# Modulated FFN, gated linear attention, long convolution and FFN over 256 tokens

A Trainium2 kernel in raw Bass, and a series of changes to it. Each change is traced through the code, then its result is given.

The sync engine streams weight blocks, called units, through a ring of four `raw` slots; the scalar engine rounds each into `w_hi`, the vector engine writes the remainder to `w_lo`, and the tensor engine multiplies in three passes. `hi_done`, `lo_done` and `w_used` count units in order, so each wait on them is a unit number plus a constant; `raw_in` counts each slot's loads by 16. Beside this, the modulation weights `ada_w` pass through four `ada_raw` slots in halves of 16 row blocks `m`. Six halves are formed in the filter loop and twelve in the first FFN, where `ada_x` and `ada_c` count the vector and scalar engines' uses; the first FFN runs four two-stream trips, eight one-stream trips and nine without modulation. The mixing stage then loops over `PAIRS` of heads, and a second FFN and the output store end the kernel.

## The inputs

The reference program's inputs, by name, type and shape:

~~~text
x: float32 [1, 256, 2048]
c: float32 [1, 2048]
ctx: float32 [1, 256, 2048]
c_ctx: float32 [2048]
ada_w: float32 [1, 2048, 18432]
ada_b: float32 [1, 18432]
norm_ffn1: float32 [1, 2048]
ffn1_w1: float32 [1, 2048, 5632]
ffn1_w3: float32 [1, 2048, 5632]
ffn1_w2: float32 [1, 5632, 2048]
norm_mix: float32 [1, 2048]
w_in: float32 [1, 2048, 8192]
hg_lb_logits: float32 [2, 2, 1024]
hg_norm: float32 [1, 1024]
hy_conv_w: float32 [1, 3, 3072]
hy_conv_b: float32 [1, 3072]
filt_w1: float32 [1, 33, 64]
filt_b1: float32 [1, 64]
filt_w2: float32 [1, 64, 64]
filt_b2: float32 [1, 64]
filt_w3: float32 [1, 64, 64]
filt_b3: float32 [1, 64]
filt_freq: float32 [1, 64]
filt_w_out: float32 [1, 64, 4096]
hy_d: float32 [1, 2, 1024]
w_out: float32 [1, 2048, 2048]
norm_ffn2: float32 [1, 2048]
ffn2_w1: float32 [1, 2048, 5632]
ffn2_w3: float32 [1, 2048, 5632]
ffn2_w2: float32 [1, 5632, 2048]
final_norm: float32 [2048]
~~~

## The kernel

This version passes the check below. Parts that the changes do not touch are left out, as marked.

~~~python
from contextlib import ExitStack
import numpy as np
import concourse.bass as bass
from concourse import mybir
F32 = mybir.dt.float32
F32R = mybir.dt.float32r
I32 = mybir.dt.int32
ACT = mybir.ActivationFunctionType
ALU = mybir.AluOpType
P = 128
D = 2048
KB = D // P
SEQ = 256
CTX = 256
TB = SEQ // P
FF = 5632
CHUNK = 256
N_CHUNK = FF // CHUNK
N_MOD = 9
EPS = 1e-6
HEADS = 8
PAIRS = HEADS // 2
DK = 128
HG = HEADS * DK
HY = D - HG
GRID_W = 64
FILT_EMB = 33
FILT_ORDER = 64
LEVELS = 8
UNIT = 1024
RING = 4
KG = KB // 4
TWO_PI = 2.0 * np.pi
U_FFN1 = 0
U_CTX = U_FFN1 + 12 * N_CHUNK
U_HG = U_CTX + 12 * PAIRS
U_HY = U_HG + 20 * PAIRS
U_OUT = U_HY + 12 * PAIRS
U_FFN2 = U_OUT + 4 * (KB // 2)
U_END = U_FFN2 + 12 * N_CHUNK
ADA_FIRST = 3
HALF = 1024
ADA_FIRST_H = 2 * ADA_FIRST
ADA_BOTH = 4
ADA_LATENT = 8
FILT_STEPS = 4
ADA_BODY = 3 * KB
ADA_PE = (3, 6, 9, 12, 15)
ADA_EW = KB - len(ADA_PE)
T_COS, T_SIN, T_COSN, T_SINN, T_ITR, T_ITI = 0, 512, 1024, 1280, 1792, 2304
T_COLS = 2816
# ... lines 52 to 56 left out
    def blocks(m):
        return m.reshape(TB, P, m.shape[1]).transpose(1, 0, 2).reshape(P, -1)
# ... lines 59 to 86 left out
class Units:
    def __init__(self, base, it=0, per=0):
        self.base, self.it, self.per = base, it, per
    def slot(self, j):
        return j % RING
    def number(self, j):
        return self.it * self.per + (self.base + j) if self.per else self.base + j
    def loads(self, j):
        n = (self.base + j) // RING + 1
        return self.it * (self.per // RING) + n if self.per else n
def build(nc, i, out):
    with ExitStack() as life:
        def sem(name):
            return life.enter_context(nc.semaphore(name))
        def sb(name, shape, dt=F32, scope=life):
            return scope.enter_context(nc.sbuf_tensor(name, shape, dt))
# ... lines 103 to 231 left out
        bank = [life.enter_context(nc.psum_tensor(f"bank{n}", [P, 512], F32)) for n in range(8)]
        spec_dram = nc.dram_tensor("spec_spill", [2, P, 6, HY], F32, kind="Internal").ap()
# ... lines 234 to 273 left out
        def norm_sems(tag):
            return {n: sem(f"{tag}_{n}") for n in ("sq", "sum", "mean", "root", "rstd", "xn", "hi", "lo")}
        n1, nctx, nx, n2, nf = [norm_sems(t) for t in ("n1", "nc", "nx", "n2", "nf")]
        mod_done = sem("mod_done")
        def ffn_sems(tag):
            return {n: sem(f"{tag}_{n}") for n in ("silu", "gmul", "ghi", "glo", "bdone", "bfree")}
        fa, fb_ = ffn_sems("ffn1"), ffn_sems("ffn2")
        def chain_sems(tag, names):
            return {n: sem(f"{tag}_{n}") for n in names}
# ... lines 283 to 288 left out
        fin = chain_sems("fin", ("o", "tr", "ev", "dma"))
        def load_unit(sy, un, j, src):
            n = un.number(j)
            if not (isinstance(n, int) and n < RING):
                sy.wait_ge(lo_done, n - RING + 1)
            a = src.shape[1]
            sy.dma_start(raw[un.slot(j)][:].rearrange("p (a c) -> p a c", a=a), src).then_inc(raw_in[un.slot(j)], 16)
        def col_src(w, kg, c0):
            return w[kg * 4 * P:(kg + 1) * 4 * P, bass.ds(c0, 256)].rearrange("(k p) c -> p k c", p=P)
        def row_src(w, chunk, q):
            return w[bass.ds(chunk * CHUNK, CHUNK), q * 512:(q + 1) * 512].rearrange("(f p) c -> p f c", p=P)
        def round_unit(ac, un, j):
            ac.wait_ge(raw_in[un.slot(j)], un.loads(j) * 16)
            ac.wait_ge(w_used, un.number(j) + 1)
            nc.scalar.activation(w_hi[un.slot(j)][:], raw[un.slot(j)][:], ACT.Copy).then_inc(hi_done, 1)
        def rest_unit(ve, un, j):
            ve.wait_ge(hi_done, un.number(j) + 1)
            nc.vector.tensor_tensor(w_lo[un.slot(j)][:], raw[un.slot(j)][:], w_hi[un.slot(j)][:].bitcast(F32),
                                    ALU.subtract).then_inc(lo_done, 1)
        def used(un, j):
            return un.number(j) + 1 + RING
        AHEAD = 2
        def three_pass(o, slot, c0, hi, lo, start, stop):
            nc.tensor.matmul(o, w_hi[slot][:, c0:c0 + P], hi, start=start, stop=False, skip_group_check=True)
            nc.tensor.matmul(o, w_hi[slot][:, c0:c0 + P], lo, start=False, stop=False, skip_group_check=True)
            return nc.tensor.matmul(o, w_lo[slot][:, c0:c0 + P], hi, start=False, stop=stop, skip_group_check=True)
        def col_unit(pe, un, j, kg, outs2, hi, lo, shared):
            pe.wait_ge(lo_done, un.number(j) + 1)
            for k in range(4):
                kb = 4 * kg + k
                for b in range(2):
                    last = three_pass(outs2[b], un.slot(j), k * 256 + b * P, hi(kb), lo(kb),
                                      kb == 0 and (b == 0 or not shared), kb == KB - 1)
            last.then_inc(w_used, 1)
        def norm_act(ac, s, src, ntok):
            for kb in range(KB):
                if kb >= 2:
                    ac.wait_ge(s["sum"], kb - 1)
                for t, part in enumerate(src):
                    ins = nc.scalar.activation(sq[kb % 2][:, t * 256:(t + 1) * 256], part[:, kb, :], ACT.Square)
                ins.then_inc(s["sq"], 1)
            ac.wait_ge(s["mean"], 1)
            nc.scalar.activation(root[:, 0:ntok], bank[7][:, 0:ntok], ACT.Sqrt, bias=EPS).then_inc(s["root"], 1)
        def norm_dve(ve, s, ntok):
            for kb in range(KB):
                ve.wait_ge(s["sq"], kb + 1)
                if kb == 0:
                    nc.vector.tensor_copy(sq_sum[:, 0:ntok], sq[0][:, 0:ntok]).then_inc(s["sum"], 1)
                else:
                    ve.wait_ge(s["sum"], kb)
                    nc.vector.tensor_tensor(sq_sum[:, 0:ntok], sq_sum[:, 0:ntok], sq[kb % 2][:, 0:ntok],
                                            ALU.add).then_inc(s["sum"], 1)
            ve.wait_ge(s["root"], 1)
            nc.vector.reciprocal(rstd[:, 0:ntok], root[:, 0:ntok]).then_inc(s["rstd"], 1)
        def norm_pe(pe, s, ntok):
            pe.wait_ge(s["sum"], KB)
            nc.tensor.matmul(bank[7][:, 0:ntok], ones_d[:], sq_sum[:, 0:ntok], start=True, stop=True).then_inc(s["mean"], 1)
# ... lines 346 to 348 left out
            def scaled(kb):
                if kb >= 2:
                    ve.wait_ge(s["lo"], kb - 1)
                for t, part in enumerate(src):
                    ins = nc.vector.scalar_tensor_tensor(
                        out=xn[kb % 2][:, t * 256:(t + 1) * 256], in0=part[:, kb, :],
                        scalar=scale_a[:, which, kb, tcs[t]:tcs[t] + 1], in1=rstd[:, t * 256:(t + 1) * 256],
                        op0=ALU.mult, op1=ALU.mult)
                ins.then_inc(s["xn"], 1)
# ... lines 358 to 368 left out
        def modulate_act(ac, s, which, hi, tcs):
            shift = (0, 3, 6)[which]
            for kb in range(KB):
                ac.wait_ge(s["xn"], kb + 1)
                for t in range(len(tcs)):
                    ins = nc.scalar.activation(hi(t, kb), xn[kb % 2][:, t * 256:(t + 1) * 256], ACT.Identity,
                                               bias=mods[:, shift, kb, tcs[t]:tcs[t] + 1])
                ins.then_inc(s["hi"], 1)
# ... lines 377 to 379 left out
        n2["hi_ap"] = lambda t, kb: h2_hi[:, kb, :]
        def ffn_loops(eng, base, body, loops, before=lambda ada: None):
            start = 0
            for count, ada in loops:
                before(ada)
                with eng.Fori(0, count) as it:
                    body(Units(base + 8 + 12 * start, it, 12), it + start if start else it, ada, it)
                start += count
        F1_LOOPS = ((ADA_BOTH, 2), (ADA_LATENT, 1), (N_CHUNK - 1 - ADA_BOTH - ADA_LATENT, 0))
        F2_LOOPS = ((N_CHUNK - 1, 0),)
        def ffn_sync(sy, base, w1, w3, w2, loops):
            un = Units(base)
            for j in range(8):
                load_unit(sy, un, j, col_src(w1 if j < 4 else w3, j % 4, 0))
            def body(un, c, ada, it):
                for j in range(12):
                    if j < 8:
                        load_unit(sy, un, j, col_src(w1 if j < 4 else w3, j % 4, (c + 1) * CHUNK))
                    else:
                        load_unit(sy, un, j, row_src(w2, c, j - 8))
                    for m in ada_at(j - 3) if ada else ():
                        sy.wait_ge(ada_x, c * KB + (RING + ADA_FIRST_H * ADA_EW + m - 3))
                        if ada == 2:
                            sy.wait_ge(ada_c, c * KB + (RING + ADA_FIRST_H * ADA_EW + m - 3))
                        load_ada(sy, m, c + ADA_FIRST_H)
            def before(ada):
                if ada == 1:
                    sy.wait_ge(ada_c, RING + ADA_FIRST_H * ADA_EW + ADA_BOTH * KB)
            if len(loops) > 1:
                sy.wait_ge(ada_pe, 1 + ADA_FIRST_H)
            ffn_loops(sy, base, body, loops, before)
            un = Units(base + 8 + 12 * (N_CHUNK - 1))
            for j in range(4):
                load_unit(sy, un, j, row_src(w2, N_CHUNK - 1, j))
        ada_w = i["ada_w"][0]
        def ada_at(j):
            return range(2 * j, 2 * j + 2) if 0 <= j < 8 else ()
        def load_ada(sy, m, half):
            sy.dma_start(ada_raw[m % RING][:], ada_w[m % KB * P:(m % KB + 1) * P, bass.ds(half * HALF, HALF)]
                         ).then_inc(ada_in[m % RING], 16)
        def ada_landed(eng, m, first, it, per):
            eng.wait_ge(ada_in[m % RING], (it * (per // RING) + ((first + m) // RING + 1)) * 16)
        def ew_before(m):
            return sum(n % KB not in ADA_PE for n in range(m))
        def pe_before(m):
            return m - ew_before(m)
        def first_slot_free(sy, m, it):
            last = m - RING
            wrap = ADA_BODY if last < 0 else 0
            if (last + wrap) % KB in ADA_PE:
                value = pe_before(last + wrap + 1) - (pe_before(ADA_BODY) if wrap else 0)
                sy.wait_ge(ada_used, it * pe_before(ADA_BODY) + (RING + value))
            else:
                value = ew_before(last + wrap + 1) - (ew_before(ADA_BODY) if wrap else 0)
                sy.wait_ge(ada_x, it * ew_before(ADA_BODY) + (RING + value))
                sy.wait_ge(ada_c, it * ew_before(ADA_BODY) + (RING + value))
        def first_units(ms):
            return [m for m in ms if m % KB not in ADA_PE]
        def ada_vector(ve, m, x_done, half):
            kb = m % KB
            if kb == 0:
                ve.wait_ge(ada_pe, half + 1)
                nc.vector.tensor_scalar(ada_sum[0], ada_raw[m % RING][:], silu_c[:, kb, 0:1], None, ALU.mult
                                        ).then_inc(ada_x, 1)
            else:
                ve.wait_ge(ada_x, x_done)
                nc.vector.scalar_tensor_tensor(out=ada_sum[0], in0=ada_raw[m % RING][:], scalar=silu_c[:, kb, 0:1],
                                               in1=ada_sum[0], op0=ALU.mult, op1=ALU.add).then_inc(ada_x, 1)
        def ada_scalar(ac, m, n, added, half):
            kb = m % KB
            if kb == 0:
                ac.wait_ge(ada_pe, half + 1)
                dst = ada_sum[1]
            else:
                ac.wait_ge(ada_add, added)
                dst = ada_prod[n % 2][:]
            nc.scalar.activation(dst, ada_raw[m % RING][:], ACT.Copy, scale=silu_c[:, kb, 1:2]).then_inc(ada_c, 1)
        def ada_gpsimd(po, n, c_done, added):
            po.wait_ge(ada_c, c_done)
            po.wait_ge(ada_add, added)
            nc.gpsimd.tensor_tensor(ada_sum[1], ada_sum[1], ada_prod[n % 2][:], ALU.add).then_inc(ada_add, 1)
        def ada_total(pe, to, streams, fresh):
            for b in range(HALF // P):
                for t in range(streams):
                    ins = nc.tensor.matmul(bank[to][:, 2 * b + t:2 * b + t + 1], ada_sum[t][:, b * P:(b + 1) * P],
                                           ones_1[:, 0:1], start=fresh and b == 0 and t == 0, stop=True,
                                           skip_group_check=True)
            ins.then_inc(ada_pe, 1)
        mods_flat = mods[:].rearrange("p m k t -> p (m k) t")
        def ada_take(ve, half, to, streams):
            ve.wait_ge(ada_pe, half + 2)
            nc.vector.tensor_copy(mods_flat[:, bass.ds(half * 8, 8), 0:streams],
                                  bank[to][:, 0:16].rearrange("p (b t) -> p b t", t=2)[:, :, 0:streams]).then_inc(ada_out, 1)
        DOWN = {512: (4, 5, 6), 256: (4, 5, 6, 7)}
        def up_bank(b, ntok):
            return bank[b][:, 0:ntok] if ntok == 512 else bank[b // 2][:, b % 2 * 256:(b % 2 + 1) * 256]
        def ffn_pe(pe, s, base, hi, lo, g_hi, g_lo, ntok, loops):
            downs = DOWN[ntok]
            def out(b):
                return up_bank(b, ntok)
            def up(un, j, c):
                if c is not None and j in (0, 4):
                    pe.wait_ge(s["silu"] if j == 0 else s["gmul"], c * 2 + 2)
                b0 = 0 if j < 4 else 2
                col_unit(pe, un, j, j % 4, [out(b0), out(b0 + 1)], hi, lo, ntok == 256)
            def down(un, j, jj, c):
# ... lines 486 to 488 left out
                for q in range(4):
                    d = 4 * jj + q
                    before = d - len(downs) if d >= len(downs) else 15 - (15 - d) % len(downs) - KB
                    pe.wait_ge(s["bfree"], c * KB + (before + 1 + KB))
                    for f in range(2):
                        last = three_pass(bank[downs[d % len(downs)]][:, 0:ntok], un.slot(j), f * 512 + q * P,
# ... lines 495 to 497 left out
                    else:
                        last.then_inc(w_used, 1)
            un = Units(base)
            for j in range(8):
                up(un, j, None)
            def body(un, c, ada, it):
                for j in range(12):
                    if j < 8:
                        up(un, j, c)
                    else:
                        down(un, j, j - 8, c)
                    if ada and j == 10:
                        pe.wait_ge(ada_x, c * KB + (RING + ADA_FIRST_H * ADA_EW + KB))
                        if ada == 2:
                            pe.wait_ge(ada_add, c * (KB - 1) + (1 + ADA_FIRST_H * (ADA_EW - 1) + KB - 1))
                        pe.wait_ge(ada_out, c + (ADA_FIRST_H + 1))
                        ada_total(pe, 7, ada, True)
            ffn_loops(pe, base, body, loops)
            un = Units(base + 8 + 12 * (N_CHUNK - 1))
            for j in range(4):
                down(un, j, j, N_CHUNK - 1)
        def ffn_act(ac, s, base, sil, g, g_hi, ntok, loops):
            def silu(un, j, c):
                ac.wait_ge(w_used, used(un, j))
                for b in range(2):
                    if not (isinstance(c, int) and c == 0):
                        ac.wait_ge(s["gmul"], c * 2 + (b + 1 - 2))
                    nc.scalar.activation(sil[b][:], up_bank(b, ntok), ACT.Silu).then_inc(s["silu"], 1)
            def ghi(c):
                for b in range(2):
                    ac.wait_ge(s["gmul"], c * 2 + (b + 1))
                    nc.scalar.activation(g_hi[b][:], g[b][:], ACT.Copy).then_inc(s["ghi"], 1)
# ... lines 530 to 534 left out
            ghi(0)
            def body(un, c, ada, it):
                for j in range(12):
                    round_unit(ac, un, j + AHEAD)
                    for m in ada_at(j) if ada == 2 else ():
                        ada_landed(ac, m, ADA_FIRST_H * KB, c, KB)
                        added = 0 if m <= 1 else m - 2
                        ada_scalar(ac, m, m - 1, c * (KB - 1) + (1 + ADA_FIRST_H * (ADA_EW - 1) + added), c + ADA_FIRST_H)
                    if j == 3:
                        silu(un, j, c + 1)
                    if j == 11:
                        ac.wait_ge(w_used, used(un, j))
                        ghi(c + 1)
            ffn_loops(ac, base, body, loops)
            un = Units(base + 8 + 12 * (N_CHUNK - 1))
            for j in range(4):
                if un.number(j + AHEAD) < U_END:
                    round_unit(ac, un, j + AHEAD)
        def ffn_dve(ve, s, base, sil, g, g_hi, g_lo, ntok, res, gt, loops):
            ve.sem_inc(s["bfree"], KB)
            downs = DOWN[ntok]
            def gmul(un, j, c):
                ve.wait_ge(w_used, used(un, j))
                for b in range(2):
                    ve.wait_ge(s["silu"], c * 2 + (b + 1))
                    nc.vector.tensor_tensor(g[b][:], sil[b][:], up_bank(2 + b, ntok), ALU.mult).then_inc(s["gmul"], 1)
            def glo(c):
                for b in range(2):
                    ve.wait_ge(s["ghi"], c * 2 + (b + 1))
                    nc.vector.tensor_tensor(g_lo[b][:], g[b][:], g_hi[b][:].bitcast(F32), ALU.subtract).then_inc(s["glo"], 1)
            def add(un, j, jj, c):
                if jj == 0:
                    ve.wait_ge(s["bfree"], c * KB + KB)
                for q in range(4):
# ... lines 569 to 577 left out
                    ins.then_inc(s["bfree"], 1)
            un = Units(base)
            for j in range(8):
                rest_unit(ve, un, j + AHEAD)
            gmul(un, 7, 0)
            glo(0)
            def body(un, c, ada, it):
                for j in range(12):
                    rest_unit(ve, un, j + AHEAD)
                    if j == 7:
                        gmul(un, j, c + 1)
                    if j >= 8:
                        add(un, j, j - 8, c)
                    for m in ada_at(j) if ada else ():
                        ada_landed(ve, m, ADA_FIRST_H * KB, c, KB)
                        ada_vector(ve, m, c * KB + (RING + ADA_FIRST_H * ADA_EW + m), c + ADA_FIRST_H)
                if ada:
                    ada_take(ve, c + ADA_FIRST_H, 7, ada)
                glo(c + 1)
            ffn_loops(ve, base, body, loops)
            un = Units(base + 8 + 12 * (N_CHUNK - 1))
            for j in range(4):
                if un.number(j + AHEAD) < U_END:
                    rest_unit(ve, un, j + AHEAD)
                add(un, j, j, N_CHUNK - 1)
        def as_rows(ap, n):
            return ap.rearrange("(n p) -> n p", p=P) if len(ap.shape) == 1 else ap
        ROWS = [
            (0, 0, 128, i["ada_b"][0, 0:128 * P]),
            (1, 0, 16, i["ada_b"][0, 128 * P:144 * P]),
            (1, 16, 16, i["norm_ffn1"][0]), (1, 32, 16, i["norm_mix"][0]), (1, 48, 16, i["norm_ffn2"][0]),
            (1, 64, 16, i["final_norm"]), (1, 80, 8, i["hg_norm"][0]),
            (1, 88, 8, i["hg_lb_logits"][0, 0]), (1, 96, 8, i["hg_lb_logits"][0, 1]),
            (1, 104, 8, i["hg_lb_logits"][1, 0]), (1, 112, 8, i["hg_lb_logits"][1, 1]),
            (2, 0, 24, i["hy_conv_w"][0, 0]), (2, 24, 24, i["hy_conv_w"][0, 1]), (2, 48, 24, i["hy_conv_w"][0, 2]),
            (2, 72, 24, i["hy_conv_b"][0]), (2, 96, 16, i["c"][0]), (2, 112, 16, i["c_ctx"]),
        ]
        N_COLS = (128, 120, 128)
        C_GAIN = {0: 16, 1: 32, 2: 48}
        w_in = i["w_in"][0]
        HG_COLS = (0, HG, 2 * HG, 3 * HG, 4 * HG)
        HY_COLS = (5 * HG, 5 * HG + HY, 5 * HG + 2 * HY)
        block = life.enter_context(nc.Block())
        @block.sync
        def _(sy):
            for tile, r, n, src in ROWS:
                sy.dma_start(rows[tile][r:r + n, :], as_rows(src, n)).then_inc(small_in, 16)
            sy.dma_start(ident[:], i["t_ident"]).then_inc(small_in, 16)
            sy.dma_start(emb[:], i["t_emb"]).then_inc(small_in, 16)
            sy.dma_start(fw1[:], i["filt_w1"][0]).then_inc(small_in, 16)
            sy.dma_start(fw23[:, 0, :], i["filt_w2"][0]).then_inc(small_in, 16)
            sy.dma_start(fw23[:, 1, :], i["filt_w3"][0]).then_inc(small_in, 16)
            for n, name in enumerate(("filt_b1", "filt_b2", "filt_b3", "filt_freq")):
                sy.dma_start(fbias[:, n:n + 1], i[name][0].rearrange("(p a) -> p a", a=1)).then_inc(small_in, 16)
            sy.dma_start(dft[:], i["t_dft"]).then_inc(tab_in, 16)
            sy.dma_start(window[:].rearrange("p a c -> p (a c)"), i["t_window"]).then_inc(tab_in, 16)
            sy.dma_start(xin[:], i["x"][0].rearrange("(a p) d -> p a d", p=P)).then_inc(x_in, 16)
            sy.dma_start(yin[:], i["ctx"][0].rearrange("(a p) d -> p a d", p=P)).then_inc(y_in, 16)
            with sy.Fori(0, 2) as filt:
                for half in range(2):
                    sy.wait_ge(fs_taps_pe, filt * 8 + (half * 4 + 4))
                    for r in range(2):
                        sy.dma_start(fout[:, r, :],
                                     i["filt_w_out"][0][:, bass.ds(filt * (2 * HY) + (r * HY + half * 512), 512)]
                                     ).then_inc(fs_in, 16)
                    sy.wait_ge(fs_norm, filt * 2 + (half + 1))
                    sy.dma_start(hyd_row[:], i["hy_d"][0][bass.ds(filt, 1), half * 512:(half + 1) * 512]
                                 ).then_inc(fs_hyd, 16)
                    for m in range(24 * half, 24 * half + 24):
                        first_slot_free(sy, m, filt)
                        load_ada(sy, m, filt * 3 + m // KB)
            ffn_sync(sy, U_FFN1, i["ffn1_w1"][0], i["ffn1_w3"][0], i["ffn1_w2"][0], F1_LOOPS)
            with sy.Fori(0, PAIRS) as it:
                un = Units(U_CTX, it, 12)
                for j in range(12):
                    load_unit(sy, un, j, col_src(w_in, j % 4, it * 256 + HG_COLS[j // 4]))
            with sy.Fori(0, PAIRS) as it:
                un = Units(U_HG, it, 20)
                for j in range(20):
                    load_unit(sy, un, j, col_src(w_in, j % 4, it * 256 + HG_COLS[j // 4]))
            with sy.Fori(0, PAIRS) as it:
                un = Units(U_HY, it, 12)
                for j in range(12):
                    load_unit(sy, un, j, col_src(w_in, j % 4, it * 256 + HY_COLS[j // 4]))
            with sy.Fori(0, KB // 4) as it:
                un = Units(U_OUT, it, 8)
                for j in range(8):
                    load_unit(sy, un, j, col_src(i["w_out"][0], j % 4, it * 512 + j // 4 * 256))
            ffn_sync(sy, U_FFN2, i["ffn2_w1"][0], i["ffn2_w3"][0], i["ffn2_w2"][0], F2_LOOPS)
            for a in range(TB):
                sy.wait_ge(fin["ev"], 4 * (a + 1))
                sy.dma_start(out[0, a * P:(a + 1) * P, :], xt[:, a, :]).then_inc(fin["dma"], 16)
            sy.wait_ge(fin["dma"], 16 * TB)
        def halves(ap, m):
            return ap.rearrange("p h (n s m) -> p (h n) s m", s=2, m=m)
        @block.gpsimd
        def _(po):
# ... lines 675 to 678 left out
            with po.Fori(0, 2) as filt:
                for m in first_units(range(ADA_BODY)):
                    if m % KB:
                        n = ew_before(m) - (m // KB + 1)
                        ada_gpsimd(po, n, filt * (3 * ADA_EW) + (RING + ew_before(m) + 1),
                                   filt * (3 * (ADA_EW - 1)) + (1 + n))
            with po.Fori(0, ADA_BOTH) as it:
                for m in range(1, KB):
                    ada_gpsimd(po, m - 1, it * KB + (RING + ADA_FIRST_H * ADA_EW + m + 1),
                               it * (KB - 1) + (1 + ADA_FIRST_H * (ADA_EW - 1) + m - 1))
            with po.Fori(0, PAIRS) as it:
                po.wait_ge(cs["log"], it * 2 + 2)
                po.wait_ge(cs["init"], it + 1)
                total = cg[:].rearrange("p d h t -> p d (h t)")
                for lv in range(LEVELS):
                    m = 1 << lv
                    if lv:
                        po.wait_ge(cs["sum"], it * 24 + 3 * lv)
                    pair = total.rearrange("p d (n s) -> p d n s", s=2)
                    behind, before = halves(csum[:, 0], m)[:, :, 0, :], halves(csum[:, 1], m)[:, :, 1, :]
                    shape = list(behind.shape)
                    nc.gpsimd.tensor_tensor(behind, behind, pair[:, 0, :, 1:2].to_broadcast(shape), ALU.add
                                            ).then_inc(cs["sum"], 1)
                    nc.gpsimd.tensor_tensor(before, before, pair[:, 1, :, 0:1].to_broadcast(shape), ALU.add
                                            ).then_inc(cs["sum"], 1)
                    nxt = ctot[lv % 2][:].rearrange("p d h t -> p d (h t)")[:, :, 0:SEQ // m]
# ... lines 705 to 711 left out
            with po.Fori(0, PAIRS) as it:
                po.wait_ge(xs["init"], it + 1)
                po.wait_ge(xs["log"], it * 2 + 2)
                for lv in range(LEVELS):
                    m = 1 << lv
                    po.wait_ge(xs["exp"], it * 9 + (lv + 1))
                    if lv:
                        po.wait_ge(xs["sum"], it * 32 + 4 * lv)
                    upto, fromon = halves(xa[:, 0], m), halves(xa[:, 1], m)
                    behind, before = halves(xe[:, 0], m), halves(xe[:, 1], m)
                    shape = [P, SEQ // m, m]
                    for dst, side, tot in ((behind, 0, upto[:, :, 1, m - 1:m]), (upto, 1, upto[:, :, 0, m - 1:m]),
                                           (before, 1, fromon[:, :, 0, 0:1]), (fromon, 0, fromon[:, :, 1, 0:1])):
                        if dst is upto:
                            po.wait_ge(xs["sum"], it * 32 + (4 * lv + 1))
# ... lines 727 to 737 left out
        SMALL = 16 * (len(ROWS) + 9)
        @block.tensor
        def _(pe):
# ... lines 741 to 773 left out
            with pe.Fori(0, 2) as filt:
                for half in range(2):
                    def units(*ms):
                        for m in ms:
                            if m % KB == ADA_PE[0]:
                                pe.wait_ge(ada_out, filt * 3 + (m // KB + 1))
                            ada_landed(pe, m, 0, filt, ADA_BODY)
                            for b in range(HALF // P):
                                ins = nc.tensor.matmul(bank[6][:, 2 * b:2 * b + 2], ada_raw[m % RING][:, b * P:(b + 1) * P],
                                                       silu_c[:, m % KB, :], start=(m % KB == ADA_PE[0] and b == 0),
                                                       stop=False, skip_group_check=True)
                            ins.then_inc(ada_used, 1)
                    def total(h):
                        pe.wait_ge(ada_x, filt * (3 * ADA_EW) + (RING + (h + 1) * ADA_EW))
                        pe.wait_ge(ada_add, filt * (3 * (ADA_EW - 1)) + (1 + (h + 1) * (ADA_EW - 1)))
                        ada_total(pe, 6, 2, False)
                    def spectra(o, tab, part):
                        pe.wait_ge(fs_out, filt * 10 + (half * 5 + o + 1))
                        for a in range(TB):
                            step = 256 if tab != T_COSN else P
                            ins = nc.tensor.matmul(bank[5 if (half * 5 + o) % 2 else 7][:],
                                                   dft[:, tab + a * step:tab + a * step + P], part[:, a, :],
                                                   start=(a == 0), stop=(a == 1))
                        ins.then_inc(fs_spec, 1)
# ... lines 798 to 947 left out
        def _(ac):
            ac.sem_inc(cs["stout"], 1)
            ac.sem_inc(fs_out, 2)
            ac.sem_inc(ada_c, RING)
            ac.wait_ge(cols_done, 3)
            nc.scalar.activation(silu_c[:, :, 0], cols[2][:, 96:112], ACT.Silu)
# ... lines 954 to 966 left out
            with ac.Fori(0, 2) as filt:
                for half in range(2):
                    def products(first, end):
                        for m in first_units(range(first, end)):
                            ada_landed(ac, m, 0, filt, ADA_BODY)
                            n = ew_before(m) - (m // KB + 1)
                            ada_scalar(ac, m, n, filt * (3 * (ADA_EW - 1)) + (1 + max(n - 1, 0)), filt * 3 + m // KB)
                    products(24 * half, 24 * half + 4)
                    ac.wait_ge(fs_tz, filt * 2 + (half + 1))
                    nc.scalar.activation(tabs[:], taps[:], ACT.Abs).then_inc(fs_abs, 1)
                    products(24 * half + 4, 24 * half + 14)
                    if half:
                        ac.wait_ge(fs_dma, filt * 64 + 32)
                    for o in range(5):
                        ac.wait_ge(fs_spec, filt * 10 + (half * 5 + o + 6))
                        nc.scalar.activation(spec_out[:, o, :], bank[5 if (half * 5 + o) % 2 else 7][:], ACT.Copy
                                             ).then_inc(fs_out, 1)
                    ac.wait_ge(fs_out, filt * 10 + (half * 5 + 7))
                    dst = spec_dram[bass.ds(filt, 1)].rearrange("a p s c -> (a p) s c")[:, :, half * 512:(half + 1) * 512]
                    ac.dma_start(dst[:, 0:5, :], spec_out[:]).then_inc(fs_dma, 16)
                    ac.dma_start(dst[:, 5:6, :], spec_out[:, 1:2, :]).then_inc(fs_dma, 16)
                    products(24 * half + 14, 24 * half + 24)
                ac.wait_ge(fs_dma, filt * 64 + 64)
            for j in range(AHEAD):
                round_unit(ac, Units(0), j)
            modulate_act(ac, n1, 0, n1["hi_ap"], (0, 1))
            ffn_act(ac, fa, U_FFN1, s1, g1, g1_hi, 512, F1_LOOPS)
            ac.wait_ge(fa["bfree"], KB + KB * N_CHUNK)
            norm_act(ac, nctx, [y_res], 256)
            modulate_act(ac, nctx, 1, nctx["hi_ap"], (1,))
            def gates(s, it, d, b, k_ap, g_ap, cur, value):
                ac.wait_ge(w_used, value)
                nc.scalar.activation(k_ap, bank[b][:], ACT.Sigmoid, scale=-1.0)
                nc.scalar.activation(g_ap, bank[b][:], ACT.Sigmoid).then_inc(s["gate"], 1)
                ac.wait_ge(s["gate"], it * 2 + (d + 1))
                ac.wait_ge(s["cur"], it + 1)
                for h in range(2):
                    ins = nc.scalar.activation(g_ap[:, h * 256:(h + 1) * 256], g_ap[:, h * 256:(h + 1) * 256], ACT.Ln,
                                               scale=cur[:, 4 + 2 * d + h:5 + 2 * d + h], bias=cur[:, 2 * d + h:2 * d + h + 1])
                ins.then_inc(s["log"], 1)
# ... lines 1007 to 1010 left out
            def flat(ap):
                return ap.rearrange("p h t -> p (h t)")
            with ac.Fori(0, PAIRS) as it:
                un = Units(U_CTX, it, 12)
                for j in range(12):
                    round_unit(ac, un, j + AHEAD)
                    if j in (3, 7):
                        d = j // 4
# ... lines 1019 to 1031 left out
            with ac.Fori(0, PAIRS) as it:
                un = Units(U_HG, it, 20)
                for j in range(20):
                    round_unit(ac, un, j + AHEAD)
                    if j in (3, 7):
                        d = j // 4
# ... lines 1038 to 1050 left out
                ac.wait_ge(xs["init"], it + 1)
                for lv in range(LEVELS + 1):
                    s = lv + 1
                    if lv:
                        ac.wait_ge(xs["sum"], it * 32 + 4 * lv)
                    if lv >= 2:
                        ac.wait_ge(xs["kq"], it * 10 + (s - 1))
                    if lv < LEVELS:
                        m = 1 << lv
                        nc.scalar.activation(halves(eq[s % 2][:], m)[:, :, 1, :], halves(xa[:, 0], m)[:, :, 1, :], ACT.Exp)
# ... lines 1061 to 1105 left out
        def _(ve):
# ... lines 1107 to 1142 left out
            MAGIC = 1.5 * 2.0 ** 23
# ... lines 1144 to 1146 left out
            PI = float(np.nextafter(np.float32(np.pi), np.float32(0)))
# ... lines 1148 to 1170 left out
                    def sums(first, end):
                        for m in first_units(range(24 * half + first, 24 * half + end)):
                            ada_landed(ve, m, 0, filt, ADA_BODY)
                            ada_vector(ve, m, filt * (3 * ADA_EW) + (RING + ew_before(m)), filt * 3 + m // KB)
# ... lines 1175 to 1204 left out
            def finish_mods(m0, m1, both):
                for t in range(2):
                    for m in range(m0, m1 if t == 0 else both):
                        bias = cols[0][:, m * KB:(m + 1) * KB] if m < 8 else cols[1][:, 0:KB]
                        ins = nc.vector.tensor_tensor(mods[:, m, :, t], mods[:, m, :, t], bias, ALU.add)
                ins.then_inc(mod_done, 1)
            def norm_scale(which, m, streams):
                g = C_GAIN[which]
                for t in range(streams):
                    nc.vector.scalar_tensor_tensor(out=scale_a[:, which, :, t], in0=mods[:, m, :, t], scalar=1.0,
                                                   in1=cols[1][:, g:g + KB], op0=ALU.add, op1=ALU.mult)
            ve.wait_ge(ada_out, 1 + ADA_FIRST_H)
            finish_mods(0, ADA_FIRST, ADA_FIRST)
            ve.wait_ge(mod_done, 1)
            norm_scale(0, 1, 2)
            nc.vector.tensor_scalar(gate[:, 0], mods[:, 2], 0.5, None, ALU.mult).then_inc(mod_done, 1)
            for j in range(AHEAD):
                rest_unit(ve, Units(0), j)
            ve.wait_ge(mod_done, 2)
            modulate_dve(ve, n1, 0, [x_res, y_res], lambda t, kb: h1_lo[:, t, kb, :], (0, 1))
# ... lines 1225 to 1235 left out
            with ve.Fori(0, PAIRS) as it:
# ... lines 1237 to 1240 left out
                for j in range(12):
                    rest_unit(ve, un, j + AHEAD)
            norm_dve(ve, nx, 256)
            ve.wait_ge(cs["stout"], 1 + PAIRS)
            modulate_dve(ve, nx, 1, [x_res], lambda t, kb: hx_lo[:, kb, :], (0,))
            ve.wait_ge(msk_in, 16)
            with ve.Fori(0, PAIRS) as it:
                un = Units(U_HG, it, 20)
                nc.vector.tensor_copy(s_cur[:].rearrange("p n c -> p (n c)"),
                                      states[:, bass.ds(it, 1)].rearrange("p a n c -> p (a n c)"))
                nc.vector.tensor_copy(x_cur[:], hg_cols[:, bass.ds(it, 1), :].rearrange("p a c -> p (a c)")).then_inc(xs["cur"], 1)
                nc.vector.memset(xe[:], 0.0).then_inc(xs["init"], 1)
                for j in range(20):
                    rest_unit(ve, un, j + AHEAD)
                def keys(s):
                    b = s % 2
                    if s >= 2:
                        ve.wait_ge(xs["score"], it * 9 + (s - 1))
                    if s == 0:
                        ve.wait_ge(xs["k"], it * 2 + 2)
                        ve.wait_ge(xs["v"], it * 3 + 2)
                        nc.vector.tensor_tensor(lk[b][:], xk[:, 0], xk[:, 1], ALU.add)
                        nc.vector.tensor_copy(lq[b][:], xq[:]).then_inc(xs["kq"], 1)
                        return
                    ve.wait_ge(xs["exp"], it * 9 + s)
                    nc.vector.tensor_tensor(lq[b][:], xq[:], eq[b][:], ALU.mult)
                    if s <= LEVELS:
                        m = 1 << (s - 1)
                        for side in range(2):
                            ins = nc.vector.tensor_tensor(halves(lk[b][:], m)[:, :, side, :], halves(xk[:, side], m)[:, :, side, :],
                                                          halves(ek[b][:], m)[:, :, side, :], ALU.mult)
                    else:
                        ins = nc.vector.tensor_tensor(lk[b][:], xq[:], ek[b][:], ALU.mult)
                    ins.then_inc(xs["kq"], 1)
                keys(0)
                for s in range(LEVELS + 1):
                    keys(s + 1)
                    ve.wait_ge(xs["score"], it * 9 + (s + 1))
                    scores = bank[5 + s % 2][:].rearrange("p (n c) -> p n c", n=4)
                    if s == 0:
                        nc.vector.tensor_tensor(prob[:], scores, ident[:].rearrange("p (a c) -> p a c", a=1).to_broadcast([P, 4, P]),
                                                ALU.mult).then_inc(xs["pred"], 1)
                    elif s < LEVELS:
                        ve.wait_ge(xs["pred"], it * 9 + (s + 2))
                        nc.vector.tensor_copy(spec_mark[:], ident[:, 0:1])
                        nc.vector.copy_predicated(prob[:], mask[:, s - 1:s, :].to_broadcast([P, 4, P]), scores
                                                  ).then_inc(xs["pred"], 1)
                    else:
                        nc.vector.tensor_copy(cross[:], scores).then_inc(xs["pred"], 1)
                ve.wait_ge(xs["root"], it + 1)
                nc.vector.reciprocal(rstd[:], root[:]).then_inc(xs["rstd"], 1)
                ve.wait_ge(xs["rstd"], it + 1)
                for h in range(2):
                    ins = nc.vector.scalar_tensor_tensor(out=onorm[:, h, :], in0=bank[3][:, h * 256:(h + 1) * 256],
                                                         scalar=x_cur[:, 8 + h:9 + h], in1=rstd[:, h * 256:(h + 1) * 256],
                                                         op0=ALU.mult, op1=ALU.mult)
                ins.then_inc(xs["on"], 1)
                ve.wait_ge(xs["on"], it + 1)
                ve.wait_ge(xs["v"], it * 3 + 3)
                nc.vector.tensor_tensor(mix[:, bass.ds(it * 2, 2), :], onorm[:], xg[:], ALU.mult).then_inc(xs["mix"], 1)
            with ve.Fori(0, PAIRS) as it:
                un = Units(U_HY, it, 12)
                nc.vector.tensor_copy(y_cur[:], hy_cols[:, bass.ds(it, 1), :].rearrange("p a c -> p (a c)")).then_inc(ys["cur"], 1)
                for j in range(12):
                    rest_unit(ve, un, j + AHEAD)
                    if j % 4 == 3:
                        p = j // 4
                        ve.wait_ge(ys["cb"], it * 3 + (p + 1))
# ... lines 1309 to 1343 left out
            with ve.Fori(0, KB // 4) as it:
                un = Units(U_OUT, it, 8)
                for j in range(8):
                    rest_unit(ve, un, j + AHEAD)
                    if j % 4 == 3:
                        ve.wait_ge(w_used, used(un, j))
# ... lines 1350 to 1364 left out
_INS = ['x', 'c', 'ctx', 'c_ctx', 'ada_w', 'ada_b', 'norm_ffn1', 'ffn1_w1', 'ffn1_w3', 'ffn1_w2', 'norm_mix', 'w_in',
# ... lines 1366 to 1368 left out
def kernel(**inputs):
# ... lines 1370 to 1373 left out
    for name, a in [(n, inputs[n]) for n in _INS] + list(shape_tables().items()):
        a = np.ascontiguousarray(a)
        arrays[f"in_{name}_dram"] = a
        args[name] = nc.dram_tensor(f"in_{name}_dram", a.shape, mybir.dt.from_np(a.dtype), kind="ExternalInput").ap()
    out = nc.dram_tensor("out_0_dram", (1, SEQ, D), F32, kind="ExternalOutput").ap()
# ... lines 1379 to 1382 left out
~~~

## The check

Each version is built for the chip and then run in the instruction-level simulator with its race detector on. The run must end, and the outputs must be finite and agree with the reference within bounds. A version can fail by a data race (a PSUM bank conflict among them), a semaphore race, a deadlock, NaN or inf, wrong values, a read of memory that it has not written, or a refusal by the build. The simulator fills memory that was never written with NaN and refuses most reads of bytes that still belong to an earlier tile.

## Change 1, to the kernel above

~~~diff
--- before.py
+++ after.py
@@ -397,7 +397,7 @@
                         load_unit(sy, un, j, col_src(w1 if j < 4 else w3, j % 4, (c + 1) * CHUNK))
                     else:
                         load_unit(sy, un, j, row_src(w2, c, j - 8))
-                    for m in ada_at(j - 3) if ada else ():
+                    for m in ada_at(j) if ada else ():
                         sy.wait_ge(ada_x, c * KB + (RING + ADA_FIRST_H * ADA_EW + m - 3))
                         if ada == 2:
                             sy.wait_ge(ada_c, c * KB + (RING + ADA_FIRST_H * ADA_EW + m - 3))
~~~

In `ffn_sync`, the `ada_raw` loads are issued at steps `j` 0 to 7 of an iteration instead of 3 to 10. Two things are to be checked: whether the `ada_x` and `ada_c` counts awaited at each step are reachable without a unit that `load_unit` issues later, and whether those counts still cover every reader of the slot `m % RING` being overwritten.

At step `j` the sync engine calls `load_unit` for unit `j` and then waits for `m` = 2j and 2j + 1. The larger count ends with `m` = 2j - 3, which `ffn_dve` and `ffn_act` form at their step j - 2. Those steps begin with `rest_unit` and `round_unit` on unit j - 2 + `AHEAD` = j, already issued. For `j` 0 and 1 the counts end at `m` 12 to 15 of the half before, formed behind units 8 and 9 of that trip. The first wait on the present half comes at `j` 2, after units 0 and 1, which steps 10 and 11 of the trip before use. Every count is reachable.

Load `m` waits until `m - 4`, or `m + 12` of the half before, is counted: the last user of slot `m % RING`. `ada_vector` and `ada_scalar` each add one per `m`, and in these trips the tensor engine reads `ada_sum`, not `ada_raw`. One-stream trips have only the vector reader, and `before` first waits for `ada_c` at 134, which covers every scalar product. The filter loop's readers stand behind `sy.wait_ge(ada_pe, 1 + ADA_FIRST_H)`.

Verdict: it passes the check.

Result: the version passed the check.

## Change 2, on top of change 1

This one passes the check and is taken as given; a later change starts from it.

~~~diff
--- before.py
+++ after.py
@@ -413,7 +413,7 @@
                 load_unit(sy, un, j, row_src(w2, N_CHUNK - 1, j))
         ada_w = i["ada_w"][0]
         def ada_at(j):
-            return range(2 * j, 2 * j + 2) if 0 <= j < 8 else ()
+            return range(2 * j, 2 * j + 2) if j < 8 else ()
         def load_ada(sy, m, half):
             sy.dma_start(ada_raw[m % RING][:], ada_w[m % KB * P:(m % KB + 1) * P, bass.ds(half * HALF, HALF)]
                          ).then_inc(ada_in[m % RING], 16)
~~~

## Change 3, on top of change 2

~~~diff
--- before.py
+++ after.py
@@ -397,7 +397,7 @@
                         load_unit(sy, un, j, col_src(w1 if j < 4 else w3, j % 4, (c + 1) * CHUNK))
                     else:
                         load_unit(sy, un, j, row_src(w2, c, j - 8))
-                    for m in ada_at(j) if ada else ():
+                    for m in ada_at(j - 3) if ada else ():
                         sy.wait_ge(ada_x, c * KB + (RING + ADA_FIRST_H * ADA_EW + m - 3))
                         if ada == 2:
                             sy.wait_ge(ada_c, c * KB + (RING + ADA_FIRST_H * ADA_EW + m - 3))
@@ -985,7 +985,7 @@
                     dst = spec_dram[bass.ds(filt, 1)].rearrange("a p s c -> (a p) s c")[:, :, half * 512:(half + 1) * 512]
                     ac.dma_start(dst[:, 0:5, :], spec_out[:]).then_inc(fs_dma, 16)
                     ac.dma_start(dst[:, 5:6, :], spec_out[:, 1:2, :]).then_inc(fs_dma, 16)
-                    products(24 * half + 14, 24 * half + 24)
+                    products(24 * half + 13, 24 * half + 24)
                 ac.wait_ge(fs_dma, filt * 64 + 64)
             for j in range(AHEAD):
                 round_unit(ac, Units(0), j)
~~~

`ffn_sync` calls `ada_at(j - 3)` instead of `ada_at(j)`, and the scalar engine's last `products` range in each half starts at offset 13 instead of 14. Two things are to be checked: whether `ada_at(j - 3)` yields each `m` of the half once and no other, and whether the `products` ranges form each product once, keeping `ada_c` in step with its waiters.

`ffn_sync` passes -3, -2 and -1 at `j` 0 to 2, and in the version it starts from `ada_at` tests only `j < 8`. Each trip with modulation therefore also loads `m` -6 to -1, which no engine forms. That is a fault in the first FFN, which the sync engine enters only after its filter loop.

In the filter loop at `half` 0 the ranges are 0 to 3, 4 to 13 and now 13 to 23. `m` 13 is not in `ADA_PE`, so `first_units` keeps it in both, and its product is formed twice. Slot 1 holds `m` 13 as its fourth load, and `ada_landed` waits for 4 * 16 = 64 both times. The load of `m` 17 into slot 1 asks `first_slot_free` for `ada_c` at `RING` + `ew_before(14)` = 14, which the first product of `m` 13 supplies.

From then on the load of `m` 17 and the second read of `ada_raw[1]` are unordered, a data race. It comes first: the sync engine cannot load `m` 18 until `ada_c` is 15, and that count is this second product.

Verdict: it fails with a data race.

Result: the version failed with a data race.

~~~text
RaceCondition: Single-core race (core 0)
READ(ada_raw1) without proper synchronization with prior op WRITE(ada_raw1) that updates ada_in1 to 80, but this READ only waited on ada_in1 >= 64. The prior op is SDMA packets on HWDGE queue of SP (qSPDynamicHW) engines 0,1,2,3,4,5,6,7,8,9,10,11,12,13,14,15 (#50 on engine 0).
Prior Instruction I-275 :  SP DMACopy out=[dt.float32@ada_raw1_set:[[1024, 128], [1, 1024]], R64[SP_bcreg0_lo:SP_bcreg0_hi]] in=[dt.float32@in_ada_w_dram_set:R[SP_tmp_273][[18432, 128], [1, 1024]], R64[SP_bcreg0_lo:SP_bcreg0_hi]] queue=qSPDynamicHW mode=Copy oob_is_err=True cce_op=AluOpType.bypass single_packet=False ant_dge_precooked=True  update:S[ada_in1]+=16
[cut]
~~~

## Change 4, to the kernel above

~~~diff
--- before.py
+++ after.py
@@ -1258,7 +1258,7 @@
                         ve.wait_ge(xs["score"], it * 9 + (s - 1))
                     if s == 0:
                         ve.wait_ge(xs["k"], it * 2 + 2)
-                        ve.wait_ge(xs["v"], it * 3 + 2)
+                        ve.wait_ge(xs["v"], it * 3 + 1)
                         nc.vector.tensor_tensor(lk[b][:], xk[:, 0], xk[:, 1], ALU.add)
                         nc.vector.tensor_copy(lq[b][:], xq[:]).then_inc(xs["kq"], 1)
                         return
@@ -1272,9 +1272,7 @@
                     else:
                         ins = nc.vector.tensor_tensor(lk[b][:], xq[:], ek[b][:], ALU.mult)
                     ins.then_inc(xs["kq"], 1)
-                keys(0)
-                for s in range(LEVELS + 1):
-                    keys(s + 1)
+                def take(s):
                     ve.wait_ge(xs["score"], it * 9 + (s + 1))
                     scores = bank[5 + s % 2][:].rearrange("p (n c) -> p n c", n=4)
                     if s == 0:
@@ -1287,6 +1285,15 @@
                                                   ).then_inc(xs["pred"], 1)
                     else:
                         nc.vector.tensor_copy(cross[:], scores).then_inc(xs["pred"], 1)
+                for j in range(20):
+                    rest_unit(ve, un, j + AHEAD)
+                    if j >= 11:
+                        keys(j - 11)
+                    if j >= 13:
+                        take(j - 13)
+                keys(LEVELS + 1)
+                take(LEVELS - 1)
+                take(LEVELS)
                 ve.wait_ge(xs["root"], it + 1)
                 nc.vector.reciprocal(rstd[:], root[:]).then_inc(xs["rstd"], 1)
                 ve.wait_ge(xs["rstd"], it + 1)
~~~

The vector engine's `keys` and a new `take` are called inside a `range(20)` loop of `rest_unit` placed after them, and `keys(0)` waits for `xs["v"]` at `it * 3 + 1`. Two things are to be checked: whether `rest_unit` runs once per unit, so that `lo_done` matches `un.number`, and whether that `xs["v"]` count guarantees that `xq` is written.

Ahead of `keys` the vector engine's trip already has `for j in range(20):` with `rest_unit(ve, un, j + AHEAD)`, and the diff leaves it in place. The added loop calls `rest_unit` on the same 20 units again, so `lo_done` rises by 40 per trip where `un.number` rises by 20.

Take trip 0, where `U_HG` = 312. The first loop splits units 314 to 333. Unit 334, the third of the next trip, goes into `raw[2]`, and its `load_unit` waits for `lo_done` at 331, reached when unit 330 is split at `j` 16. The second loop opens with unit 314, also slot 2. Its only wait, `hi_done` at 315, was met long before and says nothing about unit 334. The subtract reads `raw[2]` while that load may be writing it: a data race.

The lowered `xs["v"]` wait covers one of the three counts per pair, so that wait alone no longer puts the copy of `xq` behind the second. That may be a further fault, but `keys(0)` is first called at `j` 11 of the added loop, after the read at `j` 0.

Verdict: it fails with a data race.

Result: the version failed with a data race.

~~~text
RaceCondition: Single-core race (core 0)
READ(raw2) without proper synchronization with prior op WRITE(raw2) that updates raw_in2 to 1344, but this READ only waited on raw_in2 >= 1328. The prior op is SDMA packets on HWDGE queue of SP (qSPDynamicHW) engines 0,1,2,3,4,5,6,7,8,9,10,11,12,13,14,15 (#664 on engine 0).
Prior Instruction I-1282 :  SP DMACopy out=[dt.float32@raw2_set:[[1024, 128], [256, 4], [1, 256]], R64[SP_bcreg0_lo:SP_bcreg0_hi]] in=[dt.float32@in_w_in_dram_set:R[SP_tmp_1280][[8192, 128], [1048576, 4], [1, 256]], R64[SP_bcreg0_lo:SP_bcreg0_hi]] queue=qSPDynamicHW mode=Copy oob_is_err=True cce_op=AluOpType.bypass single_packet=False ant_dge_precooked=True  update:S[raw_in2]+=16
[cut]
~~~
